# A change to a kernel

A Trainium2 kernel in raw Bass. Each change is traced through the code before it is run; then its result is given, and at the end why.

## The inputs

From the reference program:

~~~python
D_MODEL = 1024
BATCH = 1
SEQ = 512
DEPTH = 1
N_MOD = 6
EPS = 1e-6
GM_CHUNK = 128
GM_HEAD = 128
GM_GROUPS = D_MODEL // GM_HEAD
GM_WIDTH = GM_GROUPS * GM_HEAD
SSM_INNER = 2 * D_MODEL
SSM_HEAD_DIM = 64
SSM_HEADS = SSM_INNER // SSM_HEAD_DIM
SSM_GROUPS = 8
SSM_STATE = 128
SSM_CONV = 4
SSM_CHUNK = 128
CONV_DIM = SSM_INNER + 2 * SSM_GROUPS * SSM_STATE
D_FF = 4 * D_MODEL
IN_SIZES = (GM_WIDTH, GM_WIDTH, SSM_INNER, CONV_DIM, SSM_HEADS, D_MODEL, D_MODEL)
IN_WIDTH = sum(IN_SIZES)
CHUNK = 64
D_MIX = D_MODEL
D_POOL = D_MIX // 2
POOL_WINDOWS = (2, 4, 8, 16)
N_POOL_GROUPS = len(POOL_WINDOWS)
POOL_GROUP = D_POOL // N_POOL_GROUPS
D_RWKV = D_MIX - D_POOL
RWKV_HEAD = 64
N_RWKV_HEADS = D_RWKV // RWKV_HEAD
DECAY_LORA = 64
AAA_LORA = 64
D_SHIFT = 3 * D_RWKV + DECAY_LORA + AAA_LORA
D_IN = 2 * D_POOL + D_SHIFT + D_RWKV
NORM_EPS = 1e-6
GN_EPS = 64e-5
_drawn_inputs = setup_inputs
def setup_inputs(seed=0):
    out = dict(first_inputs(seed))
    for name, value in second_inputs(seed + 1).items():
        if name != "x":
            out[name + "_2"] = value
    return out
def setup_inputs(seed=0):
    import zlib
    import numpy as np
    out = dict(_drawn_inputs(seed))
    spreads = {}
    factors = {'b_mod': 2.683,
     'gm_norm_w': 8.0,
     'gm_bs': 3.859,
     'conv_b': 8.0,
     'd_skip': 5.315,
     'ssm_norm_w': 5.3,
     'pool_scale_2': 3.527,
     'a0_2': 3.133,
     'k_k_2': 6.323,
     'gn_gain_2': 3.035,
     'gn_bias_2': 7.32}
    for name, (base, spread) in spreads.items():
        noise = np.random.default_rng([zlib.crc32(name.encode()), seed]).standard_normal(out[name].shape)
        drawn = base * np.exp(spread * noise) if base else spread * noise
        out[name] = jnp.asarray(drawn.astype(out[name].dtype))
    for name, factor in factors.items():
        out[name] = (out[name] * factor).astype(out[name].dtype)
    return out
~~~

## The kernel

This version passes the check below. Parts that the changes do not touch are left out, as marked.

~~~python
from contextlib import ExitStack
import concourse.bass as bass
from concourse import mybir
F32 = mybir.dt.float32
F32R = mybir.dt.float32r
BF16 = mybir.dt.bfloat16
U8 = mybir.dt.uint8
ALU = mybir.AluOpType
ACTF = mybir.ActivationFunctionType
P = 128
EM05 = 0.6065306597126334
T = 512
# ... lines 13 to 19 stand in the diff
OFF2 = dict(ua=0, ga=512, r=1024, k=1536, v=2048, lr=2560, gb=2688)
WINDOWS = [[("k", 0), ("r", 0), ("v", 0), ("gb", 0), ("ua", 0)],
           [("k", 1), ("r", 1), ("v", 1), ("ga", 0), ("gb", 1), ("ua", 1)],
           [("k", 2), ("r", 2), ("v", 2), ("ga", 1), ("gb", 2), ("ua", 2)],
           [("k", 3), ("r", 3), ("v", 3), ("ga", 2), ("gb", 3), ("ua", 3), ("ga", 3)]]
# ... lines 25 to 27 left out
def build_program(nc, A, out, blocks):
    ctx = ExitStack()
    def sb(name, shape, dt=F32, c=ctx):
        return c.enter_context(nc.sbuf_tensor(name, shape, dt))
    def sem(name):
        return ctx.enter_context(nc.semaphore(name))
    def region(kb, *tensors):
        with ExitStack() as c:
            if kb:
                sb(f"pad_{tensors[0][0]}", [P, kb * 256], F32, c)
            return [sb(*t, c=c) for t in tensors]
    XT = sb("XT", [P, KT, T])
    ident = sb("ident", [P, P])
# ... lines 41 to 48 stand in the diff
    pcB = sb("pcB", [P, 128])
    pcC = sb("pcC", [P, 64])
    modc = sb("modc", [P, 48])
    opc = sb("opc", [P, 16])
    small = sb("small", [P, 64])
    cact = sb("cact", [P, 8])
    raw = [sb(f"raw{i}", [P, KT, 128]) for i in range(3)]
    whi = [sb(f"whi{i}", [P, KT, 128], F32R) for i in range(3)]
    wlo = [sb(f"wlo{i}", [P, KT, 128], F32R) for i in range(3)]
    Hh = sb("Hh", [P, KT, T], F32R)
    Hl = sb("Hl", [P, KT, T], F32R)
    tmp = [sb(f"tmp{i}", [P, T]) for i in range(3)]
# ... lines 61 to 63 left out
    YB, = region(0, ("YB", [P, 16, T]))
    V, = region(32, ("V", [P, NC, D]))
    mbuf = region(98, *((f"mbuf{i}", [P, KT, P]) for i in range(2)))
    CF = [region(kb, *((f"cf{i}{j}", [P, T]) for j in range(6))) for i, kb in enumerate((32, 48))]
    YA, = region(48, ("YA", [P, KT, T]))
    (bsb, dts, bc, *stemps) = region(
        64, ("bsb", [P, KT, P]), ("dts", [P, 8, P]), ("bc", [P, 3, 32]),
        *((f"dec{i}", [P, T]) for i in range(2)),
        *((f"xn{i}", [P, T]) for i in range(2)),
        *((f"ch{i}", [P, T]) for i in range(2)),
        *((f"yv{i}", [P, T]) for i in range(2)),
        *((f"xdt{i}", [P, 256]) for i in range(2)),
# ... lines 76 to 84 stand in the diff
    nrml = region(68, *((f"nrml{i}", [P, T], F32R) for i in range(2)))
    idr, = region(72, ("idr", [P, 4], F32R))
    wsT, wraw = region(74, ("wsT", [P, KT, P]), ("wraw", [P, KT, P]))
    GA, = region(82, ("GA", [P, KT, T]))
    GB, = region(32, ("GB", [P, KT, T]))
    R2h, R2l = region(48, ("R2h", [P, KT, T], F32R), ("R2l", [P, KT, T], F32R))
    YBh, YBl = region(0, ("YBh", [P, 16, T], F32R), ("YBl", [P, 16, T], F32R))
    mac = region(106, *((f"mac{i}", [P, P]) for i in range(4)))
    pr = region(64, *((f"pr{i}", [P, P]) for i in range(3)))
    xnat, xs = region(0, ("xnat", [P, NC, D]), ("xs", [P, NC, D]))
    wm = region(32, *((f"wm{i}", [P, KT, 256]) for i in range(4)))
    wm += region(73, *((f"wm{i}", [P, KT, 256]) for i in range(4, 8)))
# ... lines 97 to 118 left out
    BK = [PS[:, i, :] for i in range(8)]
# ... lines 120 to 126 left out
    at = 0
    for name, ap, n in (("c", vec("c"), 8), ("b_mod", vec("b_mod"), 48), ("conv_b", vec("conv_b"), 32),
                        ("gm_norm_w", vec("gm_norm_w"), 8), ("ssm_norm_w", vec("ssm_norm_w"), 16),
                        ("final_norm_w", vec1("final_norm_w"), 8), ("norm_gain_2", vec("norm_gain_2"), 8)):
        at = put(fill1, 1, at, name, ap, n)
    put(fill2, 0, 0, "conv_w", A["conv_w"].rearrange("a k (n p) -> (a k n) p", p=P), 128)
    at = 0
    for name, ap, n in (("pool_scale_2", vec("pool_scale_2"), 4), ("shift_mu_2", vec("shift_mu_2"), 13),
# ... lines 135 to 139 left out
        at = put(fill2, 2, at, name, ap, n)
# ... lines 141 to 151 left out
    tiles, tile0 = [], {}
    def weight(name, *aps):
        tile0[name] = len(tiles)
# ... lines 155 to 161 left out
    for kind in ("v", "u", "ga", "gb"):
# ... lines 163 to 186 left out
    def last_tile(name):
        return tile0[name] + (2 if name[0] == "f2" else 1)
    N_PAR2 = 16 * 11
    N_BC, N_WS, N_W2 = N_PAR2 + 64, N_PAR2 + 80, N_PAR2 + 128
    s_const, s_par, s_par2 = sem("s_const"), sem("s_par"), sem("s_par2")
    s_x = [sem(f"s_xl{c}") for c in range(NC)]
# ... lines 193 to 198 stand in the diff
    s_rx, s_xt0, s_xrs, s_xsp = sem("s_row_x"), sem("s_xt0"), sem("s_x_rstd"), sem("s_x_spread")
    s_cact, s_mrow, s_mt, s_ms = sem("s_cact"), sem("s_mrow"), sem("s_mod_rows"), sem("s_mod_sum")
    s_modc, s_hb, s_xtt = sem("s_modc"), sem("s_hb"), sem("s_x_turned")
# ... lines 202 to 208 stand in the diff
    s_yinv, s_yhi, s_idr = sem("s_yinv"), sem("s_yinv_hi"), sem("s_id_rounded")
    s_vg, s_vt, s_v = sem("s_vg"), sem("s_v_turned"), sem("s_v")
    s_wt, s_wsT, s_vsq, s_vn = sem("s_ws_turned"), sem("s_wsT"), sem("s_vsq"), sem("s_vn")
    s_ug, s_sg, s_sgq, s_ya = sem("s_ug"), sem("s_sgu"), sem("s_sgu_q"), sem("s_ya")
# ... lines 213 to 254 left out
    for q, (kind, m) in enumerate(MODS):
# ... lines 256 to 265 left out
    for i, kind in enumerate(("b2", "b1")):
# ... lines 267 to 331 left out
    h4 = lambda ap: ap.rearrange("p (h d) -> p h d", h=4)
    DT, AA, CU, NCU, EC, WE, EL, SC = (dts[:, i, :] for i in range(8))
# ... lines 334 to 340 left out
    def sp_program(sp):
        def load(t):
            if t >= 3:
                sp.wait_ge(s_wlo, t - 2)
            kt = tiles[t].shape[1]
            sp.dma_start(raw[t % 3][:, 0:kt, :], tiles[t]).then_inc(s_raw[t % 3], 16)
        def load_mod(q):
            if q < 2:
                sp.wait_ge(s_yb, 16)
            else:
                sp.wait_ge(s_mac, q - 1)
            sp.dma_start(mbuf[q % 2][:, :, :], cols(W_MOD, (16 + q) * 128)).then_inc(s_mraw[q % 2], 16)
        def load_x(c):
            sp.dma_start(xnat[:, c, :], A["x"][0, c * 128:(c + 1) * 128, :]).then_inc(s_x[c], 16)
        def load_mod0(i):
            sp.dma_start(wm[i][:, :, :], cols(W_MOD, i * 256, 256)).then_inc(s_wm[i], 16)
        load_x(0)
        load_x(1)
        for to, ap in fill1:
            sp.dma_start(to, ap).then_inc(s_par, 16)
# ... lines 361 to 366 left out
        sp.wait_ge(s_wm[MOD0[7]], 16)
        for to, ap in fill2:
            sp.dma_start(to, ap).then_inc(s_par2, 16)
        for t in range(3, 6):
            load(t)
        sp.wait_ge(s_pc, 5)
        for i, name in enumerate(("dt_bias", "a_log", "d_skip")):
# ... lines 374 to 382 stand in the diff
            if t in mod_after:
                load_mod(mod_after[t])
            if t == tile0[("lr", 0)] + 2:
                sp.wait_ge(s_relu, 1)
                sp.dma_start(Z["WU"][0:64, :], A["w_up_2"][0]).then_inc(s_par2, 16)
                sp.dma_start(Z["WU"][64:128, :], A["a_up_2"][0]).then_inc(s_par2, 16)
                sp.dma_start(Z["PW"][:, :].rearrange("p (g d) -> p g d", g=4),
                             A["pool_w_2"][0].rearrange("g c d -> c g d")).then_inc(s_par2, 16)
        for c in range(NC):
            for half, sm in enumerate((s_ot, s_od)):
                sp.wait_ge(sm, c + 1)
                sp.dma_start(out[0, c * 128:(c + 1) * 128, half * 512:half * 512 + 512],
                             OT[:, c, half * 512:half * 512 + 512]).then_inc(s_out, 16)
        sp.wait_ge(s_out, 32 * NC)
# ... lines 397 to 400 left out
    def pool_program(pool):
        pool.memset(ident[:, :], 0.0).then_inc(s_const, 1)
        pool.wait_ge(s_const, 1)
        pool.affine_select(out=ident[:, :], in_=ident[:, :], compare_op=ALU.not_equal, fill=1.0, base=0,
                           pattern=[[-1, P]], channel_multiplier=1).then_inc(s_const, 1)
        pool.memset(ones[:, :], 1.0).then_inc(s_const, 1)
        pool.wait_ge(s_const, 3)
# ... lines 408 to 426 stand in the diff
        for q in range(32):
            w = mbuf[q % 2]
            pool.wait_ge(s_mraw[q % 2], 16 * (q // 2 + 2))
            pool.tensor_tensor(w[:, :, :], w[:, :, :], cact[:, :].unsqueeze(2).to_broadcast([P, KT, P]),
                               ALU.mult).then_inc(s_pool, 1)
            own += 1
            for n in (4, 2):
                pool.wait_ge(s_pool, own)
                pool.tensor_tensor(w[:, 0:n, :], w[:, 0:n, :], w[:, n:2 * n, :], ALU.add).then_inc(s_pool, 1)
# ... lines 436 to 439 left out
            pool.tensor_tensor(mac[q % 4][:, :], w[:, 0, :], w[:, 1, :], ALU.add).then_inc(s_mac, 1)
# ... lines 441 to 472 left out
        for q, n in enumerate(LEVELS):
# ... lines 474 to 480 left out
            m2(pool.affine_select(out=mv, in_=mv, compare_op=ALU.is_ge, fill=0.0, base=0,
                                  pattern=[[-2 * n, nb], [0, n]], channel_multiplier=1))
            pool.wait_ge(s_m2, n2)
            m2(pool.affine_select(out=mv, in_=mv, compare_op=ALU.is_ge, fill=0.0, base=n - 1,
                                  pattern=[[2 * n, nb], [0, n]], channel_multiplier=-1))
# ... lines 486 to 490 left out
        for m8, base, step, mult in ((M_LO, -1, -1, 1), (M_SU, -1, 1, -1), (M_U, 0, 1, -1)):
            pool.wait_ge(s_m2, n2)
            m2(pool.affine_select(out=mt[:, :], in_=ones[:, :], compare_op=ALU.is_ge, fill=0.0, base=base,
                                  pattern=[[step, P]], channel_multiplier=mult))
# ... lines 495 to 500 left out
    def pe_program(pe):
# ... lines 502 to 508 left out
        def gemm(name, xh, xl, base=None, at=(), order=None, free=False):
# ... lines 510 to 512 left out
            for t in range(first, end):
# ... lines 514 to 517 left out
                for k in (order or range(kt)):
                    kk = (t - first) * KT + k
                    at_k = order.index(k) if order else kk
                    if base is not None:
                        pe.wait_ge(s_hi, base + at_k + 1)
                        pe.wait_ge(s_lo, base + at_k + 1)
# ... lines 524 to 534 left out
        def gemm_two(names, xh, xl, base):
# ... lines 536 to 539 left out
            for k in range(KT):
                pe.wait_ge(s_hi, base + k + 1)
                for i, name in enumerate(names):
                    bank, s = ring[name][0], tile0[name] % 3
                    pe.matmul(bank[:, :], whi[s][:, k, :], xh[:, k, :], start=k == 0, stop=False)
                    if i == 0:
                        pe.wait_ge(s_lo, base + k + 1)
# ... lines 547 to 554 left out
        def x_turned(c):
            pe.wait_ge(s_x[c], 16)
            for m in range(KT):
                if c == 2 and m == KT - 1:
                    pe.wait_ge(s_pc, 3)
# ... lines 560 to 562 left out
        pe.wait_ge(s_const, 5)
# ... lines 564 to 572 left out
        pe.wait_ge(s_xrs, 1)
        for c in range(NC):
            ms = pe.matmul(BK[7][:, c * 128:(c + 1) * 128], small[:, 4 + c:5 + c].to_broadcast([P, P]), ident[:, :],
                           start=True, stop=True)
# ... lines 577 to 583 stand in the diff
                pe.wait_ge(s_mrow, n - 1)
            pe.wait_ge(s_wm[MOD0[n]], 16)
            for k in range(KT):
                q = 32 * (k % 4)
                ms = pe.matmul(BK[3 + n % 2][q:q + 32, 0:256], cact[:, k:k + 1].to_broadcast([P, 32]), wm[MOD0[n]][:, k, :],
# ... lines 589 to 646 left out
        def dt_steps():
            for s in range(48):
                if s == 1:
                    pe.wait_ge(s_dta, 1)
                    for c in range(NC):
# ... lines 652 to 654 left out
                if s == 19:
                    pe.wait_ge(s_modc, 8)
                    pe.wait_ge(s_hb, 8)
                    pe.wait_ge(s_dtv, 5)
                    pe.wait_ge(s_const, 4)
# ... lines 660 to 703 stand in the diff
                pe.wait_ge(s_xw, n + 1)
                if n > 0:
                    pe.wait_ge(s_st, 3 * g + c)
                pe.matmul(BK[5][:, 0:256], xn[n % 2][:, 256:384], xw[n % 2][:, :], start=True, stop=True).then_inc(s_sn, 1)
            def output(c):
                n = 4 * g + c
                pe.wait_ge(s_dtv, 7)
                pe.wait_ge(s_xdt, n + 1)
                pe.wait_ge(s_M, n + 1)
                if g > 0 or c > 1:
                    pe.wait_ge(s_ev, 4 * g + 2 * (c // 2))
                if c > 0:
                    pe.wait_ge(s_ch, 3 * g + c)
                    pe.wait_ge(s_st, 3 * g + c)
                for p in range(2):
                    to = lambda a: BK[7][64 * a:64 * a + 64, p * 256 + c % 2 * 128:p * 256 + c % 2 * 128 + 128]
# ... lines 720 to 723 left out
                    if c > 0:
                        for a in range(2):
                            h = 2 * p + a
                            ms = pe.matmul(to(a), state[(c - 1) % 2][:, h * 64:(h + 1) * 64],
                                           ch[n % 2][:, h * 128:(h + 1) * 128], start=False, stop=True)
                ms.then_inc(s_yi, 1)
            for s in range(48):
                for c in range(NC):
                    if s == 10 * c + 12:
                        output(c)
                        if c < NC - 1:
# ... lines 735 to 744 stand in the diff
            pe.wait_ge(fs, fv)
            pe.wait_ge(s_mac, q + 1)
            pe.matmul(bank[:, 0:1], mac[q % 4][:, :], ones[:, 0:1], start=True, stop=True).then_inc(s_mtot, 1)
        ALL = range(KT)
        side[0] = dt_steps()
        for g in range(8):
            for j in range(0 if g else 2, 4):
                gemm(("cv", 4 * g + j), Hh, Hl, None, ALL)
# ... lines 753 to 771 left out
        pe.wait_ge(s_ch, 24)
# ... lines 773 to 804 left out
        for q, (kind, m) in enumerate(MODS):
# ... lines 806 to 822 left out
        def sums(n, src, ac):
# ... lines 824 to 826 left out
            for c in range(NC):
                pe.matmul(bank[:, c:c + 1], src[:, c * 128:(c + 1) * 128], ones[:, 0:1], start=c == 0, stop=False,
                          skip_group_check=True)
        def sums_last(n, src, sq):
            bank = ring[("sums", n)][0]
            pe.wait_ge(s_sq, sq)
            for c in range(NC):
                ms = pe.matmul(bank[:, c:c + 1], src[:, c * 128:(c + 1) * 128], ones[:, 0:1], start=False, stop=True,
                               skip_group_check=True)
# ... lines 836 to 907 left out
        def rwkv(f):
# ... lines 909 to 1046 left out
            for c in range(1, 8):
                j, par = divmod(c, 2)
                ms = pe.matmul(BK[5 + par][:, j * 64:(j + 1) * 64], Sb[:, c, :], Rp[:, c, :], start=False, stop=c >= 6,
                               skip_group_check=True)
# ... lines 1051 to 1114 left out
        for c in range(NC):
            pe.matmul(BK[7][:, c:c + 1], acc[:, c * 128:(c + 1) * 128], ones[:, 0:1], start=c == 0, stop=False,
                      skip_group_check=True)
        pe.wait_ge(s_sq, 32)
        for c in range(NC):
            ms = pe.matmul(BK[7][:, c:c + 1], tmp[1][:, c * 128:(c + 1) * 128], ones[:, 0:1], start=False, stop=True,
                           skip_group_check=True)
# ... lines 1122 to 1127 left out
    def act_program(act):
# ... lines 1129 to 1136 left out
        def hi(t):
# ... lines 1138 to 1144 left out
            act.activation(whi[s][:, 0:kt, :], raw[s][:, 0:kt, :], ACTF.Copy).then_inc(s_whi, 1)
# ... lines 1146 to 1156 left out
        act.wait_ge(s_pc, 3)
# ... lines 1158 to 1162 left out
        act.activation(small[:, 4:8], small[:, 4:8], ACTF.Sqrt, bias=EPS, scale=1.0 / D).then_inc(s_rx, 1)
        def mod_row(n):
# ... lines 1165 to 1167 left out
            act.activation(mrow[n % 2][:, :], BK[3 + n % 2][:, 0:256], ACTF.Copy).then_inc(s_mrow, 1)
        def h_hi(m):
            act.wait_ge(s_hb, m + 1)
            act.wait_ge(s_modc, 2 * (m // 2) + 2)
            act.activation(Hh[:, m, :], tmp[m % 3][:, :], ACTF.Identity, bias=modc[:, m:m + 1]).then_inc(s_hi, 1)
# ... lines 1173 to 1179 left out
        def dt_steps():
            for s in range(48):
                if s == 0:
                    act.wait_ge(s_tile, 1)
                    act.wait_ge(s_lo, 8)
                    act.activation(tmp[0][0:32, :], ring[("dt", 0)][0][0:32, :], ACTF.Copy).then_inc(s_dta, 1)
                if s == 2:
                    act.wait_ge(s_par2, N_BC)
                    act.activation(bc[:, 1, :], bc[:, 1, :], ACTF.Exp).then_inc(s_dta, 1)
                if s == 4:
                    act.wait_ge(s_dtv, 1)
                    act.activation(DT, SC, ACTF.Abs).then_inc(s_dta, 1)
                    act.wait_ge(s_dta, 3)
                    act.activation(DT, DT, ACTF.Exp, scale=-1.0).then_inc(s_dta, 1)
                if s == 7:
                    act.wait_ge(s_dtv, 2)
                    act.activation(AA, CU, ACTF.Ln).then_inc(s_dta, 1)
# ... lines 1197 to 1224 stand in the diff
            tile = (2 * g, 2 * g + 1, 16 + g, 24 + g)[j]
            a = tmp[1 + q % 2]
            for k in range(KT):
                if k == 0:
                    bank = bank_of(("cv", q))
                    if q >= 2:
                        act.wait_ge(s_c3, q - 1)
                    act.activation(xr[q % 2][:, 3:T + 3], bank[:, :], ACTF.Copy).then_inc(s_cx, 1)
                if k == 1:
                    if q == 0:
                        act.wait_ge(s_pc, 6)
                    elif q >= 2:
                        act.wait_ge(s_F, 6 * ((q - 2) // 4) + (q - 2) % 4 + 1)
                    act.activation(a[:, :], bank[:, :], ACTF.Identity, scale=cw(3, tile),
                                   bias=col("conv_b", tile)).then_inc(s_ca, 1)
# ... lines 1240 to 1245 left out
        def gate_z(i):
            g, j = divmod(i, 2)
            for k in range(KT):
                if k == 0:
                    bank = bank_of(("z", i))
                    if g >= 2:
                        act.wait_ge(s_yb, 2 * g - 2)
                    act.activation(CF[g % 2][4 + j][:, :], bank[:, :], ACTF.Tanh, scale=0.5).then_inc(s_ct, 1)
                yield
        def ssd(g):
# ... lines 1256 to 1270 stand in the diff
                n = 4 * g + c
                act.wait_ge(s_tr, n + 1)
                if n >= 2:
                    act.wait_ge(s_M, n - 1)
                act.activation(xn[n % 2][:, :], BK[4][:, :], ACTF.Copy).then_inc(s_xn, 1)
            for s in range(48):
                for c in range(NC):
# ... lines 1278 to 1283 left out
        def tile_steps(name, n, at=2):
# ... lines 1285 to 1299 left out
                tile_steps(("cv", 4 * g + j), KT)
# ... lines 1301 to 1306 left out
        def v_copy(m):
            act.wait_ge(s_vt, m + 1)
            act.activation(V[:, :, m * 128:(m + 1) * 128], c3(ring[("vt", m)][0][:, :]), ACTF.Copy).then_inc(s_v, 1)
# ... lines 1310 to 1332 left out
        act.activation(small[:, 16:20], small[:, 16:20], ACTF.Sqrt, bias=EPS, scale=1.0 / D).then_inc(s_vsq, 1)
        def y_root(b):
            act.wait_ge(s_ysum, b + 1)
            act.activation(nrm[b][:, :], BK[5 + b][:, :], ACTF.Sqrt, bias=EPS, scale=1.0 / 1024).then_inc(s_yrt, 1)
        def y_inv_hi(b):
            act.wait_ge(s_sgq, 8)
            act.wait_ge(s_yinv, b + 1)
            act.activation(nrmh[b][:, :], nrm[b][:, :], ACTF.Copy).then_inc(s_yhi, 1)
# ... lines 1341 to 1355 left out
        for kind, G in (("ga", GA), ("gb", GB)):
            for m in range(KT):
# ... lines 1358 to 1362 left out
                if (kind, m) == ("gb", 7):
                    for k in range(KT):
                        act.wait_ge(s_hfree, k + 1) if k < 7 else act.wait_ge(s_tile, last_tile((kind, m)))
# ... lines 1366 to 1404 left out
        act.activation(small[:, 24:28], ring[("sums", 0)][0][:, 0:4], ACTF.Sqrt, bias=EPS,
                       scale=1.0 / D).then_inc(s_sqrt, 1)
# ... lines 1407 to 1411 left out
        for f in range(2):
# ... lines 1413 to 1426 left out
            for m in range(KT):
                slot(("f2", 8 * f + m))
                if f == 1:
                    act.wait_ge(s_xt, 16 + m + 1)
                    for i, to in enumerate((acc, rb)):
                        scale = 1.0 if i == 0 else col("final_norm_w", m)
# ... lines 1433 to 1443 left out
        act.activation(small[:, 24:28], ring[("sums", 1)][0][:, 0:4], ACTF.Sqrt, bias=EPS,
                       scale=1.0 / D).then_inc(s_sqrt, 1)
# ... lines 1446 to 1470 left out
        def low_rank(f, i):
# ... lines 1472 to 1474 left out
            act.activation((WSG, WA)[i][:, :], ring[(("dw", "da")[i], f)][0][:, :], ACTF.Tanh,
                           bias=Z["hwa"][:, 4 * i + f:4 * i + f + 1], scale=0.5).then_inc(s_sgm, 1)
        def prep(f):
            fx = Z[f"fx{f % 2}"]
            late = 4 if f == 0 else 0
            for s in range(8 * len(WINDOWS[f])):
# ... lines 1481 to 1520 left out
                if f == 3 and s >= 49:
                    at = {49: 0, 50: 1, 51: 2, 53: 3, 54: 4}.get(s)
# ... lines 1523 to 1635 left out
        act.activation(small[:, 24:28], BK[7][:, 0:4], ACTF.Sqrt, bias=EPS,
                       scale=1.0 / D).then_inc(s_sqrt, 1)
# ... lines 1638 to 1641 left out
    def dve_program(v):
        side, main = [iter(())], [iter(())]
        nown = 0
        def own(ins):
            nonlocal nown
            ins.then_inc(s_dve, 1)
            nown += 1
# ... lines 1649 to 1673 left out
        def cols_of(ps, dst, n, scale):
            v.tensor_scalar(dst[:, 0:n], ps, scale, None, ALU.mult).then_inc(s_pc, 1)
        v.memset(small[:, 0:1], 1e-6).then_inc(s_pc, 1)
        v.memset(small[:, 1:2], 64e-5).then_inc(s_pc, 1)
# ... lines 1678 to 1689 left out
        def h_cols(j):
            v.wait_ge(s_ms, 2 * j + 2)
            v.scalar_tensor_tensor(out=opc[:, 2 * j:2 * j + 2], in0=BK[6][:, 4 * j:4 * j + 2], scalar=1.0,
                                   in1=colr("b_mod", 8 + 2 * j, 2), op0=ALU.add, op1=ALU.add).then_inc(s_modc, 1)
            v.tensor_tensor(modc[:, 2 * j:2 * j + 2], BK[6][:, 4 * j + 2:4 * j + 4], colr("b_mod", 2 * j, 2),
                            ALU.add).then_inc(s_modc, 1)
# ... lines 1696 to 1704 left out
        def h_lo(m):
            v.wait_ge(s_hi, m + 1)
            v.wait_ge(s_modc, 2 * (m // 2) + 2)
            v.scalar_tensor_tensor(out=Hl[:, m, :], in0=tmp[m % 3][:, :], scalar=modc[:, m:m + 1],
                                   in1=Hh[:, m, :].bitcast(F32), op0=ALU.add, op1=ALU.subtract).then_inc(s_lo, 1)
        v.wait_ge(s_pc, 3)
# ... lines 1711 to 1725 left out
        v.tensor_scalar(colr("conv_b", 0, 32), colr("conv_b", 0, 32), 0.5, None, ALU.mult).then_inc(s_pc, 1)
        v.tensor_scalar(colr("ssm_norm_w", 0, 16), colr("ssm_norm_w", 0, 16), 0.5, None, ALU.mult).then_inc(s_pc, 1)
        c4 = lambda ap: ap.rearrange("p (c h) -> p c h", c=NC)
        bcast = lambda i: bc[:, i, :].unsqueeze(1).to_broadcast([P, NC, 32])
        def dt_steps():
            for s in range(48):
                if s == 2:
                    v.wait_ge(s_dtt, 1)
                    v.wait_ge(s_par2, N_BC)
                    v.tensor_tensor(c4(SC), c4(dtT[:, 0:128]), bcast(0), ALU.add).then_inc(s_dtv, 1)
# ... lines 1736 to 1738 left out
                if s == 6:
                    v.wait_ge(s_dta, 4)
                    v.tensor_scalar(CU, DT, 1.0, None, ALU.add).then_inc(s_dtv, 1)
                if s == 9:
                    v.wait_ge(s_dta, 5)
                    v.wait_ge(s_dtv, 2)
                    own(v.tensor_scalar(CU, CU, 1.0, None, ALU.subtract))
                    v.wait_ge(s_dve, nown)
                    own(v.tensor_scalar(NCU, CU, 0.0, None, ALU.is_equal))
                    v.wait_ge(s_dve, nown)
                    own(v.tensor_tensor(AA, AA, NCU, ALU.add))
                    own(v.tensor_tensor(CU, CU, NCU, ALU.add))
                if s == 10:
                    v.wait_ge(s_dve, nown)
                    own(v.reciprocal(CU, CU))
                if s == 11:
                    v.wait_ge(s_dve, nown)
                    own(v.tensor_tensor(AA, AA, CU, ALU.mult))
                    v.wait_ge(s_dve, nown)
                    own(v.tensor_tensor(AA, AA, DT, ALU.mult))
                    v.wait_ge(s_dve, nown)
                    v.scalar_tensor_tensor(out=DT, in0=SC, scalar=0.0, in1=AA, op0=ALU.max, op1=ALU.add).then_inc(s_dtv, 1)
                if s == 13:
                    v.wait_ge(s_dtv, 3)
                    own(v.scalar_tensor_tensor(out=c4(SC), in0=c4(DT), scalar=-1.0, in1=bcast(1), op0=ALU.mult,
                                               op1=ALU.mult))
                    v.wait_ge(s_dve, nown)
                    v.tensor_copy(AA, SC).then_inc(s_dtv, 2)
                if s == 20:
                    v.wait_ge(s_dta, 6)
# ... lines 1769 to 1790 stand in the diff
        def conv(q):
            g, j = divmod(q, 4)
            tile = (2 * g, 2 * g + 1, 16 + g, 24 + g)[j]
            a, b, F = tmp[1 + q % 2], xr[q % 2], CF[g % 2][j]
            for k in range(KT):
                if k in (2, 3, 4):
# ... lines 1797 to 1800 left out
                    else:
                        v.wait_ge(s_dve, nown_conv)
# ... lines 1803 to 1823 left out
        def mod_total(q):
            v.wait_ge(s_mtot, q + 1)
            v.tensor_tensor(modc[:, 16 + q:17 + q], ring[("mod", q)][0][:, 0:1], colr("b_mod", 16 + q, 1),
                            ALU.add).then_inc(s_mcol, 1)
        def ssd(g):
            F = CF[g % 2]
            colh = lambda ap, c: ap[:, c * 32 + g * 4:c * 32 + g * 4 + 4].unsqueeze(2).to_broadcast([P, 4, 64])
            def inputs(c):
                n = 4 * g + c
                v.wait_ge(s_xn, n + 1)
# ... lines 1834 to 1854 stand in the diff
                n, to = 4 * g + c, state[c % 2]
                v.wait_ge(s_sn, 3 * g + c + 1)
                if n > 0:
                    v.wait_ge(s_yi, n)
                if c == 0:
                    v.tensor_copy(to[:, :], BK[5][:, 0:256]).then_inc(s_st, 1)
                else:
                    v.wait_ge(s_st, 3 * g + c)
                    own(v.tensor_tensor(h4(to[:, :]), h4(state[(c - 1) % 2][:, :]), colh(EL, c), ALU.mult))
                    v.wait_ge(s_dve, nown)
                    v.tensor_tensor(to[:, :], to[:, :], BK[5][:, 0:256], ALU.add).then_inc(s_st, 1)
            def out_of(half, p):
                tok = slice(half * 256, half * 256 + 256)
                v.wait_ge(s_yi, 4 * g + 2 * half + 2)
                if g > 0:
                    v.wait_ge(s_yb, 2 * g - 1 + p)
                v.scalar_tensor_tensor(out=yv[p][:, tok], in0=F[p][:, tok], scalar=dcol[:, 2 * g + p:2 * g + p + 1],
                                       in1=BK[7][:, p * 256:p * 256 + 256], op0=ALU.mult, op1=ALU.add).then_inc(s_ev, 1)
# ... lines 1873 to 1895 left out
        def tile_steps(name, n, at=4):
# ... lines 1897 to 1911 left out
                tile_steps(("cv", 4 * g + j), KT, 5)
# ... lines 1913 to 1920 left out
        for q in range(2):
            v.wait_ge(s_wt, q + 1)
            v.wait_ge(s_yb, 16)
            v.tensor_tensor(wsT[:, 4 * q:4 * q + 4, :], h4(BK[5 + q][:, :]),
                            triu[:, :].unsqueeze(1).to_broadcast([P, 4, P]), ALU.mult).then_inc(s_wsT, 1)
        v.wait_ge(s_vsq, 5)
        own(v.reciprocal(small[:, 16:20], small[:, 16:20]))
        v.wait_ge(s_dve, nown)
# ... lines 1929 to 1931 left out
        def sgu(m):
# ... lines 1933 to 1936 left out
            v.scalar_tensor_tensor(out=c3(q[:, :]), in0=c3(BK[3 + m % 2][:, :]), scalar=col("gm_norm_w", m),
                                   in1=bsb[:, m, :].unsqueeze(1).to_broadcast([P, NC, P]), op0=ALU.mult,
                                   op1=ALU.add).then_inc(s_sgq, 1)
# ... lines 1940 to 1959 left out
        for q, (kind, m) in enumerate(MODS[0:24]):
# ... lines 1961 to 1993 left out
        for i, kind in enumerate(("b2", "b1")):
# ... lines 1995 to 2097 left out
        def prep(f):
# ... lines 2099 to 2102 left out
            for s in range(8 * len(WINDOWS[f])):
# ... lines 2104 to 2134 left out
                at = 17 if f else 11
# ... lines 2136 to 2196 left out
                if f == 3 and s >= 50:
                    at = {50: 0, 51: 1, 52: 2, 54: 3, 55: 4}.get(s)
# ... lines 2199 to 2404 left out
~~~

## The check

Each version is built for the chip and then run in the instruction-level simulator with its race detector on. The run must end, and the outputs must be finite and agree with the reference within bounds. A version can fail by a data race, a semaphore race, a deadlock, NaN or inf, wrong values, a read of memory that it has not written, or a refusal by the build. The simulator fills memory that was never written with NaN and refuses most reads of bytes that still belong to an earlier tile. The race detector takes semaphore waits and drains, with what follows from them, as order. Queue order serves between TensorE's matmuls and transposes, except in the row-tile case below; on another engine it does not order a compute instruction's write after an earlier compute instruction's read, whatever the distance. It also counts as data races, when nothing orders them, two engines on one PSUM bank and 32-partition quadrant, reads included; two matmuls from different row tiles of one tiling mode into one bank and quadrant; and two Pool instructions in which different Q7 cores both read or both write the same 16 partitions, the cores being counted from each operand's start partition. A wait on an engine's compute instruction covers its earlier compute instructions. Most reads of SBUF or PSUM bytes last written under another tensor's name are refused, padding included.

## Change 1, to the kernel above

~~~diff
--- before.py
+++ after.py
@@ -13,7 +13,6 @@
 NC = 4
 D = 1024
 KT = 8
-NEG = -1.0e30
 DONE = object()
 BLOCKS = (1, 2)
 OFF = dict(u=0, v=1024, z=2048, x=4096, b=6144, c=7168, dt=8192, ga=8224, gb=9248)
@@ -41,8 +40,6 @@
     ones = sb("ones", [P, P])
     triu = sb("triu", [P, P])
     identb = sb("identb", [P, P], BF16)
-    maskb = sb("maskb", [P, P], BF16)
-    sel3 = sb("sel3", [96, 32], BF16)
     selc = sb("selc", [P, 2])
     dcol = sb("dcol", [P, 16])
     pcA = sb("pcA", [P, 128])
@@ -76,9 +73,11 @@
         *((f"xw{i}", [P, 256]) for i in range(2)),
         *((f"state{i}", [P, 256]) for i in range(2)),
         *((f"xr{i}", [P, T + 3]) for i in range(2)),
-        ("er", [P, T]), ("et", [P, T]), ("midb", [P, T], BF16), ("cumb", [P, T], BF16), ("expb", [P, T], BF16))
+        ("er", [P, T]), ("et", [P, T]), *((f"crow{i}", [P, T]) for i in range(2)))
     dec, xn, ch, yv, xdt, xw, state, xr = (stemps[2 * i:2 * i + 2] for i in range(8))
-    er, et, midb, cumb, expb = stemps[16:21]
+    er, et, *crow = stemps[16:20]
+    erow = region(60, *((f"erow{i}", [P, T]) for i in range(2)))
+    cum_rows, exp_rows = (nc.dram_tensor(name, (NC, 32 * P), F32, kind="Internal").ap() for name in ("cum_rows", "exp_rows"))
     sqb = region(82, *((f"sqb{i}", [P, T]) for i in range(8)))
     nrm = region(68, *((f"nrm{i}", [P, T]) for i in range(2)))
     nrmh = region(64, *((f"nrmh{i}", [P, T], F32R) for i in range(2)))
@@ -193,6 +192,7 @@
     s_wm = [sem(f"s_wm{i}") for i in range(8)]
     s_raw = [sem(f"s_raw{i}") for i in range(3)]
     s_mraw = s_wm[4:6]
+    s_crow, s_erow = s_wm[0:2], s_wm[2:4]
     s_whi, s_wlo, s_tile = sem("s_whi"), sem("s_wlo"), sem("s_tile")
     s_dve, s_act, s_pool = sem("s_dve_own"), sem("s_act_own"), sem("s_pool_own")
     s_pt, s_pc = sem("s_par_turned"), sem("s_par_cols")
@@ -202,7 +202,7 @@
     s_mac, s_mtot, s_mcol = sem("s_mac"), sem("s_mtot"), sem("s_mcol")
     s_dtt, s_dtv, s_dta = sem("s_dt_turned"), sem("s_dt_dve"), sem("s_dt_act")
     s_cx, s_ca, s_c3, s_ct, s_F = sem("s_cx"), sem("s_ca"), sem("s_taps"), sem("s_tanh"), sem("s_F")
-    s_seg, s_tr, s_eb, s_sn, s_yi = sem("s_seg"), sem("s_tr"), sem("s_exp_rows"), sem("s_state_new"), sem("s_yi")
+    s_rows, s_tr, s_sn, s_yi = sem("s_rows_out"), sem("s_tr"), sem("s_state_new"), sem("s_yi")
     s_dec, s_xn, s_xdt, s_xw, s_M, s_ch, s_st = (sem(n) for n in ("s_dec", "s_xn", "s_xdt", "s_xw", "s_M", "s_ch", "s_st"))
     s_ev, s_yb = sem("s_y_out"), sem("s_y_gated")
     s_ysq, s_ysum, s_yrt, s_yrec, s_ysp, s_yn = (sem(n) for n in ("s_ysq", "s_ysum", "s_yroot", "s_yrec", "s_yspread", "s_yn"))
@@ -374,9 +374,36 @@
             sp.dma_start(bc[:, i, :], A[name].to_broadcast([P, 32])).then_inc(s_par2, 16)
         sp.dma_start(bsb[:, :, :], A["gm_bs"].rearrange("a g i -> a (g i)").to_broadcast([P, D])
                      .rearrange("p (g i) -> p g i", g=KT)).then_inc(s_par2, 16)
+        def rows_out():
+            sp.wait_ge(s_dta, 8)
+            for to, rows in ((cum_rows, er), (exp_rows, et)):
+                sp.dma_start(to.rearrange("c (h t) -> h c t", t=P),
+                             rows[0:32, :].rearrange("p (c t) -> p c t", c=NC)).then_inc(s_rows, 16)
+            sp.wait_ge(s_rows, 32)
+        def load_rows(n):
+            g, c = divmod(n, NC)
+            e = 3 * g + c - 1
+            at = slice(g * T, (g + 1) * T)
+            if n >= 2:
+                sp.wait_ge(s_dec, n - 1)
+            sp.dma_start(crow[n % 2][:, :], cum_rows[c:c + 1, at].to_broadcast([P, T])).then_inc(s_crow[n % 2], 16)
+            if c > 0:
+                if e >= 2:
+                    sp.wait_ge(s_ch, e - 1)
+                sp.dma_start(erow[e % 2][:, :], exp_rows[c:c + 1, at].to_broadcast([P, T])).then_inc(s_erow[e % 2], 16)
+        rows_after = {}
+        for n in range(30):
+            g, c = divmod(n, NC)
+            rows_after[(tile0[("cv", 4 * g + 4)] if g < 7 else tile0[("v", 0)]) + 5 + (10 * c + 10) // 8] = n + 2
         mod_after = {tile0[name] + 2: q for q, name in enumerate(MODS)}
         for t in range(6, NT):
             load(t)
+            if t == tile0[("z", 0)] + 5:
+                rows_out()
+                load_rows(0)
+                load_rows(1)
+            if t in rows_after:
+                load_rows(rows_after[t])
             if t == tile0[("u", 0)] + 2:
                 sp.wait_ge(s_yb, 16)
                 sp.dma_start(wraw[:, :, :], A["gm_ws"][0].rearrange("g i j -> i g j")).then_inc(s_par2, 16)
@@ -408,19 +435,10 @@
         pool.affine_select(out=triu[:, :], in_=ones[:, :], compare_op=ALU.is_ge, fill=0.0, base=0,
                            pattern=[[1, P]], channel_multiplier=-1).then_inc(s_const, 1)
         pool.tensor_copy(identb[:, :], ident[:, :]).then_inc(s_const, 1)
-        pool.memset(maskb[:, :], 0.0).then_inc(s_const, 1)
-        pool.wait_ge(s_const, 6)
-        pool.affine_select(out=maskb[:, :], in_=maskb[:, :], compare_op=ALU.is_ge, fill=NEG, base=0,
-                           pattern=[[1, P]], channel_multiplier=-1).then_inc(s_const, 1)
-        for i in range(3):
-            q = slice(32 * i, 32 * i + 32)
-            pool.wait_ge(s_const, 7 + i)
-            pool.tensor_copy(sel3[q, :], identb[q, q]).then_inc(s_const, 1)
-        pool.wait_ge(s_const, 10)
         for i in range(2):
             pool.tensor_tensor(selc[:, i:i + 1], ident[:, 64 * i:64 * i + 1], ident[:, 64 * i + 32:64 * i + 33],
                                ALU.add).then_inc(s_const, 1)
-        pool.wait_ge(s_const, 12)
+        pool.wait_ge(s_const, 7)
         pool.tensor_tensor(selc[:, 0:1], selc[:, 0:1], selc[:, 1:2], ALU.add).then_inc(s_const, 1)
         own = 0
         pool.wait_ge(s_cact, 1)
@@ -577,7 +595,7 @@
         ms.then_inc(s_xsp, 1)
         keep_busy(4, 5)
         pe.wait_ge(s_cact, 1)
-        pe.wait_ge(s_const, 13)
+        pe.wait_ge(s_const, 8)
         pe.wait_ge(s_xt0, 5)
         def mod_rows(n):
             if n >= 2:
@@ -660,44 +678,19 @@
                     pe.matmul(BK[7][:, 0:128], triu[:, :], AA, start=True, stop=True)
                     pe.matmul(BK[7][:, 128:256], ones[:, :], AA, start=True, stop=True)
                     for c in range(NC):
-                        for i in range(3):
-                            ms = pe.matmul(BK[6][32 * i:32 * i + 32, c * 128:(c + 1) * 128], AA[:, c * 32:(c + 1) * 32],
-                                           triu[:, :], start=True, stop=True)
+                        ms = pe.matmul(BK[6][0:32, c * 128:(c + 1) * 128], AA[:, c * 32:(c + 1) * 32], triu[:, :],
+                                       start=True, stop=True)
                     ms.then_inc(s_dtt, 1)
                 yield
         def ssd(g):
             F = CF[g % 2]
-            def decay_sums(c):
-                n = 4 * g + c
-                pe.wait_ge(s_dec, n) if n > 0 else pe.wait_ge(s_pc, 5)
-                if n == 0:
-                    pe.wait_ge(s_const, 10)
-                    pe.wait_ge(s_dta, 13)
-                pe.matmul(h4(BK[3][:, :]), identb[:, :], maskb[:, :].unsqueeze(1).to_broadcast([P, 4, P]),
-                          start=True, stop=False, skip_group_check=True)
-                for h in range(4):
-                    hh = 4 * g + h
-                    ms = pe.matmul(BK[3][:, h * 128:(h + 1) * 128], sel3[:, hh:hh + 1].to_broadcast([96, P]),
-                                   cumb[0:96, c * 128:(c + 1) * 128], start=False, stop=h == 3, skip_group_check=True)
-                ms.then_inc(s_seg, 1)
             def turned(c):
                 n, sl = 4 * g + c, slice(c * 128, (c + 1) * 128)
                 pe.wait_ge(s_F, 6 * g + 4)
-                if n > 0:
-                    pe.wait_ge(s_xn, n)
+                pe.wait_ge(s_xn, n) if n > 0 else pe.wait_ge(s_pc, 5)
                 for j in range(3):
                     pe.transpose(BK[4][:, j * 128:(j + 1) * 128], F[j][:, sl], ident[:, :])
                 pe.matmul(BK[4][:, 384:512], F[2][:, sl], F[3][:, sl], start=True, stop=True).then_inc(s_tr, 1)
-            def exp_rows(c):
-                pe.wait_ge(s_dta, 16)
-                pe.wait_ge(s_dtv, 12)
-                if c + g > 1:
-                    pe.wait_ge(s_ch, 3 * g + c - 1)
-                for h in range(4):
-                    hh = 4 * g + h
-                    ms = pe.matmul(BK[6][:, h * 128:(h + 1) * 128], sel3[:, hh:hh + 1].to_broadcast([96, P]),
-                                   expb[0:96, c * 128:(c + 1) * 128], start=True, stop=True)
-                ms.then_inc(s_eb, 1)
             def state_new(c):
                 n = 4 * g + c
                 pe.wait_ge(s_xn, n + 1)
@@ -735,10 +728,7 @@
                             state_new(c)
                 for c in range(NC):
                     if s == 10 * c + 2:
-                        decay_sums(c)
                         turned(c)
-                        if c > 0:
-                            exp_rows(c)
                 yield
         def mod_total(q):
             bank, fs, fv = ring[("mod", q)]
@@ -1197,28 +1187,12 @@
                 if s == 18:
                     act.wait_ge(s_dtt, 2)
                     act.activation(EL, BK[7][:, 128:256], ACTF.Exp).then_inc(s_dta, 1)
-                    act.activation(cumb[0:96, :], BK[6][0:96, :], ACTF.Copy).then_inc(s_dta, 1)
+                    act.activation(er[0:32, :], BK[6][0:32, :], ACTF.Copy).then_inc(s_dta, 1)
                 if s == 19:
-                    act.activation(et[0:96, :], BK[6][0:96, :], ACTF.Exp).then_inc(s_dta, 1)
-                    act.wait_ge(s_dta, 8)
-                    act.activation(expb[0:96, :], et[0:96, :], ACTF.Copy).then_inc(s_dta, 1)
+                    act.activation(et[0:32, :], BK[6][0:32, :], ACTF.Exp).then_inc(s_dta, 1)
                 if s == 21:
                     act.wait_ge(s_dtv, 7)
                     act.activation(WE, WE, ACTF.Exp).then_inc(s_dta, 1)
-                if s == 24:
-                    act.wait_ge(s_dtv, 8)
-                    act.activation(cumb[32:64, :], er[32:64, :], ACTF.Copy).then_inc(s_dta, 1)
-                    act.activation(midb[64:96, :], er[64:96, :], ACTF.Copy).then_inc(s_dta, 1)
-                if s == 28:
-                    act.wait_ge(s_dtv, 11)
-                    act.activation(cumb[64:96, :], er[64:96, :], ACTF.Copy).then_inc(s_dta, 1)
-                if s == 30:
-                    act.wait_ge(s_dtv, 9)
-                    act.activation(expb[32:64, :], et[32:64, :], ACTF.Copy).then_inc(s_dta, 1)
-                    act.activation(midb[64:96, :], et[64:96, :], ACTF.Copy).then_inc(s_dta, 1)
-                if s == 34:
-                    act.wait_ge(s_dtv, 12)
-                    act.activation(expb[64:96, :], et[64:96, :], ACTF.Copy).then_inc(s_dta, 1)
                 yield
         def conv(q):
             g, j = divmod(q, 4)
@@ -1256,15 +1230,15 @@
             def decays(c, i):
                 n = 4 * g + c
                 if i == 0:
-                    act.wait_ge(s_seg, n + 1)
+                    act.wait_ge(s_crow[n % 2], 16 * (n // 2 + 2))
                     if n == 0:
                         act.wait_ge(s_dtv, 6)
                     if n >= 2:
                         act.wait_ge(s_yi, n - 1)
                 for h in (2 * i, 2 * i + 1):
                     cc = c * 32 + g * 4 + h
-                    e = act.activation(dec[n % 2][:, h * 128:(h + 1) * 128], BK[3][:, h * 128:(h + 1) * 128], ACTF.Exp,
-                                       bias=NCU[:, cc:cc + 1])
+                    e = act.activation(dec[n % 2][:, h * 128:(h + 1) * 128], crow[n % 2][:, h * 128:(h + 1) * 128],
+                                       ACTF.Exp, bias=NCU[:, cc:cc + 1])
                 if i == 1:
                     e.then_inc(s_dec, 1)
             def natural(c):
@@ -1769,22 +1743,9 @@
                     v.tensor_scalar(NCU, BK[7][:, 0:128], -1.0, None, ALU.mult).then_inc(s_dtv, 1)
                     v.wait_ge(s_dtv, 6)
                     v.tensor_tensor(WE, BK[7][:, 128:256], NCU, ALU.add).then_inc(s_dtv, 1)
-                if s == 21:
+                if s == 24:
                     v.wait_ge(s_dta, 9)
-                    v.tensor_tensor(er[0:96, :], BK[6][0:96, :], cumb[0:96, :], ALU.subtract).then_inc(s_dtv, 1)
-                if s == 22:
-                    v.tensor_tensor(et[0:96, :], et[0:96, :], expb[0:96, :], ALU.subtract).then_inc(s_dtv, 1)
-                if s == 24:
-                    v.wait_ge(s_dta, 10)
                     v.tensor_tensor(WE, WE, DT, ALU.mult).then_inc(s_dtv, 1)
-                if s == 26:
-                    v.wait_ge(s_dta, 12)
-                    v.wait_ge(s_dtv, 8)
-                    v.tensor_tensor(er[64:96, :], er[64:96, :], midb[64:96, :], ALU.subtract).then_inc(s_dtv, 1)
-                if s == 32:
-                    v.wait_ge(s_dta, 15)
-                    v.wait_ge(s_dtv, 9)
-                    v.tensor_tensor(et[64:96, :], et[64:96, :], midb[64:96, :], ALU.subtract).then_inc(s_dtv, 1)
                 yield
         for b in xr:
             v.memset(b[:, 0:3], 0.0)
@@ -1834,21 +1795,25 @@
                 if n >= 2:
                     v.wait_ge(s_yi, n - 1)
                 v.tensor_tensor(h4(xdt[n % 2][:, :]), h4(xn[n % 2][:, 0:256]), colh(DT, c), ALU.mult).then_inc(s_xdt, 1)
+                own(v.tensor_tensor(xn[n % 2][:, 384:512], xn[n % 2][:, 384:512], triu[:, :], ALU.mult))
             def inputs_end(c):
                 n = 4 * g + c
-                v.wait_ge(s_dtv, 10)
+                v.wait_ge(s_dtv, 8)
                 v.tensor_tensor(h4(xw[n % 2][:, :]), h4(xn[n % 2][:, 0:256]), colh(WE, c), ALU.mult).then_inc(s_xw, 1)
             def decayed(c):
                 n = 4 * g + c
                 d = dec[n % 2]
                 v.wait_ge(s_dec, n + 1)
-                v.tensor_tensor(h4(d[:, :]), h4(d[:, :]), xn[n % 2][:, 384:512].unsqueeze(1).to_broadcast([P, 4, P]),
-                                ALU.mult).then_inc(s_M, 1)
+                v.wait_ge(s_dve, nown)
+                v.scalar_tensor_tensor(out=h4(d[:, :]), in0=h4(d[:, :]), scalar=1.0,
+                                       in1=xn[n % 2][:, 384:512].unsqueeze(1).to_broadcast([P, 4, P]),
+                                       op0=ALU.min, op1=ALU.mult).then_inc(s_M, 1)
             def receivers(c):
                 n = 4 * g + c
                 v.wait_ge(s_F, 6 * g + 4)
-                v.wait_ge(s_eb, 3 * g + c)
-                v.tensor_tensor(h4(ch[n % 2][:, :]), h4(BK[6][:, :]),
+                e = 3 * g + c - 1
+                v.wait_ge(s_erow[e % 2], 16 * (e // 2 + 2))
+                v.tensor_tensor(h4(ch[n % 2][:, :]), h4(erow[e % 2][:, :]),
                                 F[3][:, c * 128:(c + 1) * 128].unsqueeze(1).to_broadcast([P, 4, P]),
                                 ALU.mult).then_inc(s_ch, 1)
             def state_next(c):
~~~

### Trace

1. The diff in order.
   - `NEG`, `maskb` and `sel3` go.
   - `midb`, `cumb`, `expb` give way to `crow0/1`; `erow0/1` is new at region 60; DRAM `cum_rows` and `exp_rows` are new.
   - `s_crow = s_wm[0:2]`, `s_erow = s_wm[2:4]`; `s_seg` and `s_eb` go, `s_rows` arrives.
   - SP gains `rows_out`, `load_rows` and `rows_after`.
   - Pool drops the mask and selector builds; `s_const` thresholds become 7 and 8.
   - PE: BK6 sums fill 32 partitions only; `decay_sums` and `exp_rows` go; `turned` takes the `s_pc` wait.
   - ACT drops the bf16 splits; `decays` reads `crow`.
   - DVE drops the split subtractions, masks `xn[384:512]` with `triu`, applies `min` 1.0 in `decayed`, and reads `erow` in `receivers`.

2. Constant counts. `ident` gives 1 and 2, `ones` 3, `triu` 4, `identb` 5, the two `selc` columns 6 and 7, their sum 8. Pool waits for 7 before the sum and PE for 8. The `selc` columns read `ident`, complete at count 2, after a printed wait for 3. These counts agree.

3. dt counts. On ACT: 1, 2, then `Abs` 3, `Exp` 4, `Ln` 5, `EL` 6, `er` 7, `et` 8, `WE` 9. `rows_out` waits for 8 and DVE step 24 for 9. On DVE: 1 (step 2), 2, 3, then `+2` gives 5, `NCU` 6, `WE` 7, the product 8. `inputs_end` waits for 8, which is the final `WE`. All match.

4. Space and aliases. In bytes from 64 KiB: `bsb` 4096, `dts` 4096, `bc` 384, four pairs of 512-column tiles 16384, three pairs of 256 columns 6144, `xr` 4120, `er`/`et` 4096, `crow` 4096, in all 43416. The region ends at about 106.4 KiB, so `crow1` reaches into `mac0` at 106. `mac` extends to 108, so that peak does not rise. Do `mbuf` and `mac` clobber `crow`? `load_mod` waits `s_yb` 16 for q<2, and Pool writes `mac` only after `s_mraw`. Gated output follows `s_yi`, `s_M` and `s_dec`, so every `crow` read precedes them. Closed.

5. `erow` covers 60 to 64 KiB. `CF[1]` is 48 to 60, so it stops exactly there; `CF[0]` is 32 to 44. `wm3` covers 56 to 64 and `wm6/7` lie under `crow`. Their PE reads come before the dt matmuls, and SP has waited `s_dta` 8, which follows ACT's `s_dtt` 2 wait on PE. `YA` rows 6 and 7 share the bytes afterwards; the `YA` writers' waits are left out. The rest of `YA` already overlaps `CF[1]`, which the last group reads later than its last `erow`. The printed lines show no earlier write.

6. DRAM round trip. ACT writes `er[0:32]` and `et[0:32]`; the DMA reads the same 32 partitions under those names. `c (h t) -> h c t` places head h of chunk c at columns h*128, and `at = g*T` selects heads 4g to 4g+3. SP issues the reads only after `s_rows` reaches 32. The Trainium skill's page on DMA says that queue order is not enough and the full completion count is; this wait supplies it.

7. Reused semaphores. Each `s_wm` has 16 from the initial load. `crow` n=0 needs 16*2=32; n=2 needs 48; n=31 needs 16*17=272, one initial plus sixteen loads. `erow` e=0 needs 32 and e=23 needs 16*13=208, one plus twelve. Can two loads on one semaphore be in flight together? For n=2 SP waits `s_dec` 1, so `decays(0)` has passed its own wait. For e=2 it waits `s_ch` 1, so receiver 0 has read `erow0`. For e=23 it waits 22, which is receiver 21. Both the bytes and the counts are protected. The old `s_wm` waits precede these increments through the chain in step 5.

8. Deadlock. Each cv, z and v name takes one tile of eight k steps, so six tiles carry the 48 steps of an `ssd`. For g=0, T=`cv 4`: row loads 2, 3, 4, 5 follow loads of T+6, T+7, T+8, T+10; the next group's start at T+12, so no key collides. For g=7 only c=0 and 1 exist and load rows 30 and 31 after v0+6 and v0+7, ahead of `u 0`+2. When SP stands at row 2, tiles through T+6 are loaded and `decays(0)` belongs to about tile T, so the awaited event needs no later weight. In the other direction, `load(T+6)` waits for the split of tile T+3, whose steps begin at 24, while chunk 2 begins with `turned` at 22. The splits run ahead of consumption, though their exact step is left out. `rows_out` after z0+5 waits for dt step 19, which falls in z0. No printed cycle appears.

9. Removed waits. PE's `s_pc` 5 moves into `turned(0)`, ahead of the first BK4 write. `s_eb` also ordered PE's old reads of `ch[n%2]` before `receivers` rewrote it. Is that WAR now open? `inputs(n)` waits `s_yi` n-1, meaning output n-2 is done, and `state_next` of chunk n-1 waits the same count. Both are on DVE; the step table is left out, but either one ahead of `receivers(c)` restores the order. BK6's ACT reads precede `s_dta` 8 and no printed line of the scan writes BK6 again. BK3 has no reader in the scan.

10. The mask. `xn[384:512]` is written by ACT before `s_xn`, masked once by DVE, and `decayed` waits `s_dve, nown` before reading. `triu` is covered through `s_dta` 6, `s_dtt` 2 and PE's `s_const` waits. ACT overwrites `xn` only after `s_M` n-1. PE reads columns 256:384 alone. The orientation matches: rows s, columns t, kept where t >= s.

11. Unmasked exponent. For t < s, `crow - cum` is positive and could overflow to inf over 128 steps; the sizes of `a_log` and `dt_bias` are not printed. `op0=ALU.min` with 1.0 turns inf into 1 before the multiply by masked zero, so no 0*inf NaN forms. Kept entries are at most about 1, so the clamp leaves them right. Whether a transient inf in `dec` is itself rejected cannot be settled from the lines; it is the residual risk.

12. Legality. `scalar_tensor_tensor` has SBUF inputs starting at partition 0, an immediate and a `[P,4,128]` shape. ACT takes its bias from `NCU` as before. The `[1,512]` DRAM broadcast resembles the existing `bc` load.

13. Weighing. Counts, aliases and buffer reuse hold. The riskiest new access is the reused `crow` slot, closed by `sp.wait_ge(s_dec, n - 1)`. What remains is a transient overflow in `dec` and the unseen DVE step order. The forecast is a pass.

Verdict before the run: it passes the check (chance of passing: 73 in 100).

### Result

The version produced NaN or inf.

~~~text
NonfiniteError: dt.float32@crow0_set+256:[[512, 128], [1, 128]]_acted has 34 nonfinite elements, 0.20751953125%
~~~

## Trying a fix

Step 11 found it: the unmasked `Exp` in `decays` overflows. Offset 256 in `crow0` is head 2 of the tile, and 34 of its 128 x 128 outputs are inf (0.2075 percent), rejected before `ALU.min` runs. The exponent needs its cap before `Exp`, on ACT, whose order is unchanged.

~~~diff
--- before.py
+++ after.py
@@ -204,4 +204,5 @@
     s_cx, s_ca, s_c3, s_ct, s_F = sem("s_cx"), sem("s_ca"), sem("s_taps"), sem("s_tanh"), sem("s_F")
     s_rows, s_tr, s_sn, s_yi = sem("s_rows_out"), sem("s_tr"), sem("s_state_new"), sem("s_yi")
+    s_fall = sem("s_fall")
     s_dec, s_xn, s_xdt, s_xw, s_M, s_ch, s_st = (sem(n) for n in ("s_dec", "s_xn", "s_xdt", "s_xw", "s_M", "s_ch", "s_st"))
     s_ev, s_yb = sem("s_y_out"), sem("s_y_gated")
@@ -1236,8 +1237,13 @@
                     if n >= 2:
                         act.wait_ge(s_yi, n - 1)
+                    for h in range(4):
+                        cc = c * 32 + g * 4 + h
+                        e = act.activation(dec[n % 2][:, h * 128:(h + 1) * 128], crow[n % 2][:, h * 128:(h + 1) * 128],
+                                           ACTF.Relu, bias=CU[:, cc:cc + 1], scale=-1.0)
+                    e.then_inc(s_fall, 1)
+                    act.wait_ge(s_fall, n + 1)
                 for h in (2 * i, 2 * i + 1):
-                    cc = c * 32 + g * 4 + h
-                    e = act.activation(dec[n % 2][:, h * 128:(h + 1) * 128], crow[n % 2][:, h * 128:(h + 1) * 128],
-                                       ACTF.Exp, bias=NCU[:, cc:cc + 1])
+                    e = act.activation(dec[n % 2][:, h * 128:(h + 1) * 128], dec[n % 2][:, h * 128:(h + 1) * 128],
+                                       ACTF.Exp, scale=-1.0)
                 if i == 1:
                     e.then_inc(s_dec, 1)
@@ -1741,4 +1747,5 @@
                 if s == 20:
                     v.wait_ge(s_dta, 6)
+                    v.tensor_copy(CU, BK[7][:, 0:128])
                     v.tensor_scalar(NCU, BK[7][:, 0:128], -1.0, None, ALU.mult).then_inc(s_dtv, 1)
                     v.wait_ge(s_dtv, 6)
~~~

`Relu` gives max(cum - crow, 0), so `Exp` with scale -1 stays within 0 and 1, and kept entries are unchanged. `CU` is idle after dt step 11, and the `s_dtv` 6 wait covers its new copy. `s_fall` counts one per chunk and orders the in-place `Exp`; the semaphore total only returns to its old value. The left-out step orders of ACT and DVE, and faults that the early stop hid, remain the risk. Chance of passing: 76 in 100.

The patched version passed the check.

The run confirms that capping the exponent removes the inf, and that the left-out step orders admit `s_fall` and the reuse of `CU`; nothing was run on a chip. The patch cures the fault and keeps the row loads. It costs four more ACT instructions and one wait per chunk. `op0=ALU.min` in `decayed` is now redundant and could go. The `CU` copy was not tested alone.

## Why change 1 failed

The deciding rule is in the check: the outputs must be finite, NaN or inf fails, and the run applies this to an ACT `activation`'s result on the way. Before the change `maskb`, which held `NEG` where t < s and 0 elsewhere, entered BK3 ahead of `Exp`, so no masked argument was positive.

By the code, min(inf, 1)·0 is 0, so a chip would likely be unharmed; this is not run.

The trace in hindsight. Step 11 stood at the fault and let it go: "`op0=ALU.min` with 1.0 turns inf into 1 before the multiply by masked zero". That holds for the final product, but the same step left open whether a transient inf is rejected, and the forecast was still a pass. The ACT write to `dec` comes a whole instruction earlier. Step 13 then carried the overflow as a leftover and ranked a slot reuse that its own wait closes as the riskiest access.

The printed diff pointed at it: a `NEG` mask ahead of `Exp` was removed, and a clamp to 1.0 was added that is needed only if the exponential can exceed 1. The sum runs over up to 127 steps between t and s, not the 128 of step 11, so a mean step of only about 0.7 reaches the float32 limit.

The trace's 43416 bytes and its final waits of 272 and 208 hold when recounted. Step 5 misplaced one buffer: `wm6` covers 89 to 97 KiB, so only `wm7`, at 97 to 105, lies under `crow`; the order argued there is unaffected.

To carry over. When a change moves a causal mask from before an exponential to after it, bound the exponential's argument on the masked side too: under a check that rejects inf on the way, a later clamp or zero comes too late.
